# A change to a kernel

A Trainium2 kernel in Tile. Each change is traced through the code before it is run; then its result is given, and at the end why.

## The inputs

From the reference program:

~~~python
D_MODEL = 2048
BATCH = 1
SEQ = 256
DEPTH = 1
GRID_W = 64
CTX_LEN = 256
HEAD_DIM = 128
N_HEADS = D_MODEL // HEAD_DIM
HEADS_A = N_HEADS // 2
HEADS_B = N_HEADS - HEADS_A
KV_A = 2
KV_B = 2
WINDOW = 128
BLOCK = 128
FFN_HIDDEN = -(-8 * D_MODEL // 768) * 256
ROPE_THETA = 10000.0
EPS = 1e-6
ATTN_SCALE = HEAD_DIM ** -0.5
DN_ALPHA = (2.0 * DEPTH) ** 0.25
DN_BETA = (8.0 * DEPTH) ** -0.25
QA_W = HEADS_A * HEAD_DIM
KA_W = KV_A * HEAD_DIM
QB_W = HEADS_B * HEAD_DIM
KB_W = KV_B * HEAD_DIM
IN_WIDTH = QA_W + 2 * KA_W + QB_W + 2 * KB_W
IN_SPLITS = [QA_W, QA_W + KA_W, QA_W + 2 * KA_W, QA_W + 2 * KA_W + QB_W, QA_W + 2 * KA_W + QB_W + KB_W]
MIX_WIDTH = QA_W + QB_W
kernel_name = 'hybrid_window_sink_global_qknorm_dit_layer'
_drawn_inputs = setup_inputs
def setup_inputs(seed: int = 0) -> dict:
    key = jax.random.key(seed)
    ks = jax.random.split(key, 20)
    f32 = jnp.float32
    nrm = lambda k, shape, s: jax.random.normal(k, shape, f32) * s
    D, F, L = D_MODEL, FFN_HIDDEN, DEPTH
    return {
        'x': nrm(ks[0], (BATCH, SEQ, D), 1.0),
        'c': nrm(ks[1], (BATCH, D), 1.0),
        'ctx': nrm(ks[2], (BATCH, CTX_LEN, D), 1.0),
        'c_ctx': nrm(ks[3], (D,), 1.0),
        'w_ada': nrm(ks[4], (L, D, 6 * D), 0.3 * D ** -0.5),
        'b_ada': nrm(ks[5], (L, 6 * D), 0.02),
        'w_in': nrm(ks[6], (L, D, IN_WIDTH), D ** -0.5),
        'q_norm_g': 1.0 + nrm(ks[7], (L, HEAD_DIM), 0.02),
        'k_norm_g': 1.0 + nrm(ks[8], (L, HEAD_DIM), 0.02),
        'sink_logit': nrm(ks[9], (L, HEADS_A), 0.5),
        'w_out': nrm(ks[10], (L, MIX_WIDTH, D), DN_BETA * MIX_WIDTH ** -0.5),
        'ln1_g': 1.0 + nrm(ks[11], (L, D), 0.02),
        'ln1_b': nrm(ks[12], (L, D), 0.02),
        'w_gate': nrm(ks[13], (L, D, F), D ** -0.5),
        'w_up': nrm(ks[14], (L, D, F), D ** -0.5),
        'w_down': nrm(ks[15], (L, F, D), DN_BETA * F ** -0.5),
        'ln2_g': 1.0 + nrm(ks[16], (L, D), 0.02),
        'ln2_b': nrm(ks[17], (L, D), 0.02),
    }
def setup_inputs(seed=0):
    import zlib
    import numpy as np
    out = dict(_drawn_inputs(seed))
    spreads = {}
    factors = {'ctx': 8.0,
     'c_ctx': 6.478,
     'b_ada': 7.828,
     'w_in': 3.805,
     'q_norm_g': 8.0,
     'k_norm_g': 8.0,
     'sink_logit': 8.0,
     'w_out': 3.706,
     'ln1_g': 7.826,
     'ln1_b': 8.156,
     'ln2_g': 8.492,
     'ln2_b': 8.223}
    for name, (base, spread) in spreads.items():
        noise = np.random.default_rng([zlib.crc32(name.encode()), seed]).standard_normal(out[name].shape)
        drawn = base * np.exp(spread * noise) if base else spread * noise
        out[name] = __import__('jax').numpy.asarray(drawn.astype(out[name].dtype))
    for name, factor in factors.items():
        out[name] = (out[name] * factor).astype(out[name].dtype)
    return out
~~~

## The kernel

This version passes the check below. Parts that the changes do not touch are left out, as marked.

~~~python
import heapq
import math
from contextlib import ExitStack
import numpy as np
import concourse.bass as bass
import concourse.tile as tile
from concourse import mybir
from concourse._compat import with_exitstack
from concourse.masks import make_identity
F32 = mybir.dt.float32
F32R = mybir.dt.float32r
BF16 = mybir.dt.bfloat16
# ... lines 13 to 18 left out
P = 128
D = 2048
KD = D // P
SEQ = 256
CTX = 256
NT = SEQ // P
FFN = 5632
KF = FFN // P
HD = 128
GRID_W = 64
EPS = 1e-6
SCALE = HD ** -0.5
ALPHA = 2.0 ** 0.25
NB = 512
G4 = 4
SUB = 2
NBLK = 6 * D // NB
GROUPS = ((0, 1), (1, 1), (2, 2), (4, 4), (8, 8))
BLOCKS = (2, 0, 5, 1, 3, 4)
RAW_BUFS = 4
HL_BUFS = 4
ADA_BUFS = 2
# ... lines 41 to 46 stand in the diff
ONE_F = 3
SPLIT_F = 10
# ... lines 49 to 54 stand in the diff
    def __init__(self, *pools):
        self.pools, self.pool, self.left = pools, None, 0
class Step:
    pass
class Flow:
    ENGINES = ("SP", "PE", "ACT", "DVE", "POOL")
    SAME = {"SP": 0, "PE": 0, "ACT": 60, "DVE": 80, "POOL": 80}
    OTHER = {"SP": 2000, "PE": 270, "ACT": 90, "DVE": 90, "POOL": 150}
# ... lines 63 to 69 stand in the diff
        s.after = [a if isinstance(a, tuple) else (a, 0) for a in after if a is not None]
        s.rank = (self.at if at is None else at, len(self.steps))
        for b in give:
            b.left += 1
        self.steps.append(s)
        return s
    def lag(self, a, b):
        return (self.SAME if a.eng == b.eng else self.OTHER)[a.eng]
    def forward(self):
        room, free, back, order, now = dict(self.room), dict(self.begin), [], [], 0.0
        later, ready = ({e: [] for e in self.ENGINES} for _ in range(2))
        left = {b: b.left for s in self.steps for b in s.give}
        for s in self.steps:
            s.next, s.left, s.when = [], len(s.after), 0.0
        for s in self.steps:
            for a, early in s.after:
                a.next.append((s, early))
            if not s.left:
                heapq.heappush(later[s.eng], (0.0, s.rank, s))
        while len(order) < len(self.steps):
            while back and back[0][0] <= now:
                room[heapq.heappop(back)[1]] += 1
            moved = False
            for e in self.ENGINES:
# ... lines 94 to 97 left out
                for item in sorted(ready[e]):
                    s = item[1]
                    pools = [next((p for p in b.pools if room[p] > 0), None) for b in s.take]
                    if None in pools or any(room[p] < pools.count(p) for p in pools):
# ... lines 102 to 104 left out
                    for b, p in zip(s.take, pools):
                        b.pool = p
                        room[p] -= 1
# ... lines 108 to 128 left out
        return order, max(s.start + s.ns for s in self.steps)
    def backward(self, end):
        free = {e: end for e in self.ENGINES}
        later, ready = ({e: [] for e in self.ENGINES} for _ in range(2))
        left, by, start, now = {s: len(s.next) for s in self.steps}, {s: end for s in self.steps}, {}, end
        for s in self.steps:
            if not left[s]:
                heapq.heappush(later[s.eng], (-end, -(s.start + s.ns), s.rank, s))
        while len(start) < len(self.steps):
# ... lines 138 to 152 left out
                times = [free[e] for e in self.ENGINES if free[e] < now and (ready[e] or later[e])]
                now = max(times + [-later[e][0][0] for e in self.ENGINES if later[e] and -later[e][0][0] < now])
        return start
    def run(self):
        best, end = None, math.inf
        for _ in range(self.ROUNDS):
            order, last = self.forward()
            if not order:
                break
            if last < end:
                best, end = [(s, s.start, [b.pool for b in s.take]) for s in order], last
            late = self.backward(last)
# ... lines 165 to 174 stand in the diff
              rope_cos, rope_sin, out):
    nc = tc.nc
    x, c, cx = x[0], c, cx[0]
    w_ada, w_in, w_out, w_gate, w_up, w_down = (w[0] for w in (w_ada, w_in, w_out, w_gate, w_up, w_down))
    main = ctx.enter_context(tc.tile_pool(name="main", bufs=1))
    wraw = ctx.enter_context(tc.tile_pool(name="wraw", bufs=RAW_BUFS))
    whl = ctx.enter_context(tc.tile_pool(name="whl", bufs=HL_BUFS))
    acc_ps = ctx.enter_context(tc.tile_pool(name="acc_ps", bufs=4, space=PSUM))
    wk_ps = ctx.enter_context(tc.tile_pool(name="wk_ps", bufs=4, space=PSUM))
    def acc_bank():
        return acc_ps.tile([P, NB], F32, tag="acc", name="acc")
    def wk_bank():
        return wk_ps.tile([P, NB], F32, tag="wk", name="wk")
    def run(steps):
        for s in steps:
# ... lines 190 to 195 left out
    ident = main.tile([P, P], F32, tag="ident", name="ident")
    make_identity(nc, ident)
    fill(main, 416)
    xt = main.tile([P, NT, D], F32, tag="xt", name="xt")
    stats = main.tile([P, NT, 4, 6], F32, tag="stats", name="stats")
    def raw_tile():
        return wraw.tile([P, G4 * NB], F32, tag="raw", name="raw")
    def load_raw(w, k0, nk, c0, width):
        raw = raw_tile()
        rv = raw[:, : nk * width]
        nc.sync.dma_start(
            rv.rearrange("p (k n) -> p k n", k=nk),
            w[k0 * P : (k0 + nk) * P, c0 : c0 + width].rearrange("(k p) n -> p k n", p=P),
        )
        return rv
    def load_split(w, k0, c0, nk=G4, width=NB, spare=False):
        return split_raw(load_raw(w, k0, nk, c0, width), spare)
    def split_raw(raw, spare=False):
        parts = []
        for s in range(0, raw.shape[-1], SUB * NB):
            n = min(SUB * NB, raw.shape[-1] - s)
            if spare:
                both = wraw.tile([P, 2, SUB * NB], F32R, tag="raw", name="hilo")
                hi, lo = both[:, 0, :], both[:, 1, :]
# ... lines 220 to 222 left out
            nc.scalar.copy(hi[:, :n], raw[:, s : s + n])
            nc.vector.tensor_tensor(lo[:, :n], raw[:, s : s + n], hi[:, :n].bitcast(F32), op=ALU.subtract)
            parts += [(hi[:, j : j + NB], lo[:, j : j + NB]) for j in range(0, n, NB)]
        return parts
    def split(hi, lo, src):
        nc.scalar.copy(hi, src)
        nc.vector.tensor_tensor(lo, src, hi.bitcast(F32), op=ALU.subtract)
    def mm3(ps, xh, xl, w, first, last, seeded=False):
        nc.tensor.matmul(ps, lhsT=xh, rhs=w[0], start=first, stop=False, skip_group_check=seeded)
        nc.tensor.matmul(ps, lhsT=xh, rhs=w[1], start=False, stop=False, skip_group_check=seeded)
        nc.tensor.matmul(ps, lhsT=xl, rhs=w[0], start=False, stop=last, skip_group_check=seeded)
    def rsqrt_steps(ss, n, done):
        st = {}
        def first():
            v = ss()
            st["y"] = pa.tile([P, n], F32, tag="rs_y", name="rs_y", bufs=5)
            st["t"] = pa.tile([P, n], F32, tag="rs_t", name="rs_t", bufs=5)
            nc.vector.tensor_scalar(v, v, 1.0 / HD, EPS, op0=ALU.mult, op1=ALU.add)
            nc.vector.tensor_single_scalar(st["t"].bitcast(I32), v.bitcast(I32), 1, op=ALU.logical_shift_right)
            nc.vector.tensor_scalar(st["y"].bitcast(I32), st["t"].bitcast(I32), -1.0, float(0x5F3759DF),
                                    op0=ALU.mult, op1=ALU.add)
        def newton(i):
            y, t = st["y"], st["t"]
            nc.gpsimd.tensor_mul(t, y, y)
            nc.gpsimd.tensor_mul(t, t, ss())
            nc.gpsimd.tensor_scalar(t, t, -0.5, 1.5, op0=ALU.mult, op1=ALU.add)
            nc.gpsimd.tensor_mul(y, y, t)
            if i == 2:
                done(y)
        return [first] + [lambda i=i: newton(i) for i in range(3)]
    scratch = ctx.enter_context(tc.tile_pool(name="scratch", bufs=1, space=bass.MemoryType.DRAM))
    ea = ExitStack()
    pa = ea.enter_context(tc.tile_pool(name="pa", bufs=1))
    araw = ea.enter_context(tc.tile_pool(name="araw", bufs=ADA_BUFS))
# ... lines 257 to 266 stand in the diff
    nc.vector.memset(cs[:, : KD * 4 + 32], 0.0)
    nc.scalar.activation(
        cs[:, : KD * 4].rearrange("p (k s) -> p s k", s=4)[:, 2:4, :],
        cps[:, : 2 * KD].rearrange("p (s k) -> p s k", s=2),
        AF.Silu,
    )
    sel = main.tile([P, 4], F32, tag="sel", name="sel")
    nc.vector.reduce_sum(sel, ident.rearrange("p (j s) -> p s j", j=4)[:, 0:4, :], axis=AX.X)
# ... lines 275 to 283 stand in the diff
        w = ns * width
        nk = G4 * NB // w
        def step(g):
            if g == 0:
                st["a"] = first_sums(sums(), starts, width)
            raw = raw_tile()
            vector_load(raw, starts, width, g)
            for i in range(G4 * NB // min(w, 2 * NB)):
                vector_sum(raw, st["a"], w, g, i)
            if g == KD // nk - 1:
                done(st["a"])
        return [lambda g=g: step(g) for g in range(KD // nk)]
    def first_sums(a, starts, width):
        nc.gpsimd.memset(a, 0.0)
        first_bias(a, starts, width)
        return a
    def first_bias(a, starts, width):
        for i, c0 in enumerate(starts):
            nc.sync.dma_start(a[0:1, i * width : (i + 1) * width], b_ada[0:1, c0 : c0 + width])
    def vector_load(raw, starts, width, g):
        ns = len(starts)
        nk = G4 * NB // (ns * width)
        rv = raw.rearrange("p (k i n) -> p i k n", k=nk, i=ns)
        for i, c0 in enumerate(starts):
            nc.sync.dma_start(
                rv[:, i],
                w_ada[g * nk * P : (g + 1) * nk * P, c0 : c0 + width].rearrange("(k p) n -> p k n", p=P),
            )
    def vector_sum(raw, a, w, g, i):
        piece = min(w, 2 * NB)
        f = i * piece
        j, c = f // w, f % w
        nc.vector.scalar_tensor_tensor(a[:, c : c + piece], raw[:, f : f + piece],
                                       cs[:, 4 * (g * (G4 * NB // w) + j) + 2, None], a[:, c : c + piece],
                                       op0=ALU.mult, op1=ALU.add)
    def vector_sums(width):
        return main.tile([P, 2 * NB], F32, tag="adav", name="adav")[:, :width]
    def rows_from(sb, dst, s):
        ps = wk_bank()
        nc.tensor.matmul(ps, lhsT=ones, rhs=sb[:, s : s + NB], start=True, stop=True)
        return lambda: nc.scalar.copy(dst[:, s : s + NB], ps)
    def ada_rows(c0, dst, sums):
        def done(sb):
# ... lines 327 to 329 left out
    shc = pa.tile([P, KD, 2], F32, tag="shc", name="shc")
    scc = pa.tile([P, KD, 2], F32, tag="scc", name="scc")
# ... lines 332 to 339 left out
    sinkb = pa.tile([P, 8], F32, tag="sinkb", name="sinkb")
    nsink = pa.tile([P, 8], F32, tag="nsink", name="nsink")
    identb = pa.tile([P, P], BF16, tag="identb", name="identb")
    maskb = pa.tile([P, 2, P], BF16, tag="maskb", name="maskb")
# ... lines 344 to 364 left out
    fill(pa, 448)
    F = Flow({"raw": RAW_BUFS, "araw": ADA_BUFS, "hl": HL_BUFS, "acc": 4, "wk": 4, "b4": NB4, "t2k": T2K},
             {"SP": 2100.0, "PE": 3800.0, "ACT": 4300.0, "DVE": 4000.0, "POOL": 4000.0})
    pools = {"raw": wraw, "araw": araw}
    qacc = [[pa.tile([P, NB], F32, tag=f"q{gi}{t}", name="qacc") for t in range(NT)] for gi in range(4)]
    def b4(shape, dtype, name):
        return pa.tile(shape, dtype, tag="b4", name=name, bufs=NB4)
    def t2k(name, shape=(P, NB), dtype=F32):
        return pa.tile(list(shape), dtype, tag="t2k", name=name, bufs=T2K)
    kvacc = [[b4([P, 2, NB], F32, "kvacc") for _ in range(2)] for _ in range(2)]
    kv_room = [[Buf("b4") for _ in range(2)] for _ in range(2)]
    F.room["b4"] -= 4
    for room in kv_room[0] + kv_room[1]:
# ... lines 378 to 394 stand in the diff
            hl = Buf("b4" if spare else "hl")
            hl.rooms = [hl, Buf("b4")] if spare else [hl]
            def cast(hl=hl, s=s, n=n):
                if spare:
                    hl.hi, hl.lo = (b4([P, SUB * NB], F32R, c) for c in ("hi", "lo"))
                else:
                    hl.hi = whl.tile([P, SUB * NB], F32R, tag="hi", name="hi")
                    hl.lo = whl.tile([P, SUB * NB], F32R, tag="lo", name="lo")
                nc.scalar.copy(hl.hi[:, :n], raw.t[:, s : s + n])
            def rest(hl=hl, s=s, n=n):
                nc.vector.tensor_tensor(hl.lo[:, :n], raw.t[:, s : s + n], hl.hi[:, :n].bitcast(F32), op=ALU.subtract)
            a = F.add("ACT", 60 + 0.87 * n, cast, [ld], hl.rooms)
            b = F.add("DVE", 60 + 1.06 * n, rest, [a], give=[raw])
            pieces.append((hl, (a, b)))
        return pieces
    def flow_seed(ps, src, after):
        def fn():
            ps.t, ps.seeded = acc_bank(), True
            nc.scalar.copy(ps.t, src())
        return F.add("ACT", 475, fn, after, [ps])
    def flow_products(hl, deps, ready, cols, ps, xs, first, last, prev):
        seed = first and prev is not None
        def fn():
            if first and not seed:
                ps.t, ps.seeded = acc_bank(), False
            for i, (c, x) in enumerate(zip(cols, xs)):
                xh, xl = x()
                mm3(ps.t, xh, xl, (hl.hi[:, c : c + NB], hl.lo[:, c : c + NB]),
# ... lines 423 to 431 stand in the diff
        def fn(g, i, raw, k0, k1):
            if g == i == k0 == 0:
                bank.t = wk_bank()
            for c in range(k0, k1):
                k = g * nk + c
                j = k % 4
                nc.tensor.matmul(
                    bank.t[32 * j : 32 * j + 32, :width], lhsT=cs[:, 4 * k + 2 - 2 * i : 4 * k + 34 - 2 * i],
                    rhs=raw.t[:, c * width : (c + 1) * width],
                    start=(i == 0 and k < 4), stop=(i == 1 and k >= KD - 4),
# ... lines 442 to 448 stand in the diff
                def both(g=g, r0=r0, r1=r1):
                    fn(g, 0, r0, 0, nk)
# ... lines 451 to 458 stand in the diff
            sb.t = t2k("ada")
            nc.scalar.copy(sb.t[:, :width], bank.t[:, :width])
        def sums():
            ps.t = wk_bank()
            for j in range(ncol):
                nc.tensor.matmul(ps.t[:, 4 * j : 4 * j + 4], lhsT=sb.t[:, j * P : (j + 1) * P], rhs=sel, start=True, stop=True)
        def add(i):
            pv = ps.t[:, 0 : 4 * ncol].rearrange("p (j i s) -> p j i s", i=2, s=2)
            bs, bc = (bcol[:, k : k + ncol, None].to_broadcast([P, ncol, 2]) for k in (c0 // P, c0 // P + KD))
            if i == 0:
                nc.vector.tensor_tensor(shift, pv[:, :, 0, :], bs, op=ALU.add)
            else:
# ... lines 471 to 477 stand in the diff
        parts = [(k, min(n, G4)) for k in range(k0, k0 + n, G4)]
        each = (span[1] - span[0]) / len(parts)
        for i, (k, m) in enumerate(parts):
            flow_part(k, m, span[0] + i * each, each)
    def flow_part(k0, n, at, each):
        ns = KD * n * P // (G4 * NB)
        ats = [at + each * 0.8 * (i + 0.5) / ns for i in range(ns)]
# ... lines 485 to 493 stand in the diff
        F.at = at + 0.5 * each if k0 else -2.0
        ns = dma_ns(n * P * SEQ * 4, n * P * 4)
        loads = [F.add("SP", max(ns, 500), load_x), F.add("SP", max(ns, 500), load_cx, take=[cx_room])]
        for s in range(2):
            F.at = at + (0.8 + 0.1 * s) * each
            rooms = [Buf("b4"), Buf("b4")]
            u[k0, s] = rooms, []
            for j0 in range(0, n, 2):
                nj = min(2, n - j0)
                ps, uf = Buf("wk"), Buf("t2k")
                def flip(s=s, j0=j0, nj=nj, ps=ps):
                    ps.t = wk_bank()
                    for j in range(nj):
                        for t in range(2):
# ... lines 508 to 520 stand in the diff
                    nc.scalar.copy(rooms[0].t[:, j0 : j0 + nj, :], uf.t[:, :nj, :])
                def rest(rooms=rooms, j0=j0, nj=nj, uf=uf):
                    nc.vector.tensor_tensor(rooms[1].t[:, j0 : j0 + nj, :], uf.t[:, :nj, :],
# ... lines 524 to 534 stand in the diff
        kvi = {2: 0, 5: 1}.get(b)
        gi = {0: 0, 1: 1, 3: 2, 4: 3}.get(b)
        rows = range(2 if kvi is None else 4)
        accs = [Buf("acc") for r in rows]
        sums = [qacc[gi][r] if kvi is None else kvacc[kvi][r // 2][:, r % 2, :] for r in rows]
        ends = {r: flow_seed(accs[r], lambda r=r: sums[r], [evacs[b, r], chunks[0][0][1][0]]) for r in rows} if g >= SEED_G else {}
        done = 0
        for (hl, deps), cols in chunks:
            kk = k0 + done
            base = kk - (kk - k0) % G4
            for r in rows:
                rooms, steps = u[base, r // 2]
                j0 = kk - base
                def operand(j, rooms=rooms, r=r):
                    tt = slice((r % 2) * P, (r % 2) * P + P)
                    return rooms[0].t[:, j, tt], rooms[1].t[:, j, tt]
# ... lines 551 to 556 stand in the diff
            done += len(cols)
        for r in rows:
            eng = "ACT" if g >= SEED_G or g == 0 and not (r % 2 or b < 2) else "DVE"
            def evac(dst=sums[r], ps=accs[r], eng=eng):
                if eng == "ACT":
                    nc.scalar.copy(dst, ps.t)
                elif g > 0:
                    nc.vector.tensor_add(dst, dst, ps.t)
                else:
                    nc.vector.tensor_copy(dst, ps.t)
            evacs[b, r] = F.add(eng, 520 if eng == "ACT" else 710 if g < 3 else 615, evac, [ends[r], evacs.get((b, r))], give=[accs[r]])
    def flow_blocks(g, bs, where=("raw", "araw")):
        k0, n = GROUPS[g]
# ... lines 570 to 576 stand in the diff
        for b in bs:
            chunks = []
            for c in range(0, n, G4):
                F.at = bs[b] + 0.01 * c
                for piece in flow_weights(w_in, k0 + c, min(n, G4), b * NB, NB, where):
                    chunks.append((piece, [0, NB]))
            flow_block(g, b, chunks)
    def head_rms(srcs, nh, after, scale=None):
        n = len(srcs) * nh
        st = {}
        def square(i, h):
            if i == h == 0:
                st["ss"] = pa.tile([P, n], F32, tag="ss", name="ss", bufs=6)
            sq = pa.tile([P, HD], BF16, tag="sq", name="sq", bufs=2)
            nc.scalar.activation(sq, srcs[i][:, h, :], AF.Square, accum_out=st["ss"][:, i * nh + h : i * nh + h + 1])
        def done(y):
            if scale is not None:
                f = pa.tile([P, n], F32, tag="qsc", name="qsc", bufs=4)
                nc.gpsimd.tensor_scalar_mul(f, y, scale)
# ... lines 596 to 598 left out
        for i in range(len(srcs)):
            for h in range(nh):
                squares.append(F.add("ACT", 300, lambda i=i, h=h: square(i, h), [*after, *squares[:1]]))
        prev = squares
        for i, f in enumerate(rsqrt_steps(lambda: st["ss"], n, done)):
            prev = [F.add("POOL" if i else "DVE", 1300 if i else 720, f, prev)]
        return squares, prev[0], lambda i: st["y"][:, i * nh : (i + 1) * nh]
# ... lines 606 to 618 left out
    def flow_keys(w):
# ... lines 620 to 622 left out
        rooms = [Buf("b4"), Buf("b4")]
        kT[w] = rooms, []
        root = scale = None
        if w:
            _, root, scale = head_rms([part(r) for r in range(4)], 2, ev)
# ... lines 628 to 664 left out
    def flow_queries(gi):
        rooms = [Buf("b4"), Buf("b4")]
# ... lines 667 to 669 left out
        if gi >= 2:
            sq, root, scale = head_rms([q.rearrange("p (h d) -> p h d", d=HD) for q in qacc[gi]], 4, ev, SCALE)
# ... lines 672 to 701 left out
    def flow_attend(gi, at, each):
# ... lines 703 to 705 left out
        root, scale = rms.get(gi, (None, None))
        for p in range(4):
# ... lines 708 to 732 left out
            def power(i, t=t, h0=h0, st=st, banks=banks, probs=probs):
                probs[i].t = t2k("pr")
                nc.scalar.activation(probs[i].t, banks[i].t, AF.Exp, bias=st["nm"][:, i : i + 1],
                                     scale=SCALE if gi < 2 else scale(t)[:, h0 + i : h0 + i + 1],
# ... lines 737 to 755 left out
            def get(pT=pT, st=st):
                pT.t = b4([P, 4, 2, P], F32, "pT")
                nc.sync.dma_start(pT.t.rearrange("p a h x -> p (a h x)"), st["hd"].rearrange("r i a x -> (r i) (a x)"))
            def values(pT=pT, o_ps=o_ps):
                o_ps.t = wk_bank()
                pv = pT.t.rearrange("p a h (k q) -> p k (a h) q", k=4)
                for k in range(4):
                    v = kvacc[w][k // 2][:, k % 2, (2 + kb) * HD : (3 + kb) * HD]
                    nc.tensor.matmul(o_ps.t[:, : 2 * P].rearrange("p (g q) -> p g q", q=32), lhsT=v, rhs=pv[:, k],
                                     start=k == 0, stop=k == 3)
# ... lines 766 to 806 left out
        ps = wk_bank()
# ... lines 808 to 817 left out
    def folded_columns(sb, n):
        if not grp:
            grp.append(pb.tile([P, 32], F32, tag="grp", name="grp"))
# ... lines 821 to 827 left out
        ps = wk_bank()
# ... lines 829 to 831 left out
    def second_modulation(g, sums):
        def done(sb):
# ... lines 834 to 839 left out
    def flow_vector(starts, width, a, span):
        w = len(starts) * width
        nk = G4 * NB // w
        F.at = span[0] - 20
        last = F.add("POOL", 2000, lambda: nc.gpsimd.memset(a, 0.0))
        last = F.add("SP", 500 * len(starts), lambda: first_bias(a, starts, width), [last, start])
        for g in range(KD // nk):
            F.at = span[0] + (span[1] - span[0]) * g / (KD // nk)
            room = Buf("araw")
            def load(g=g, room=room):
                room.t = araw.tile([P, G4 * NB], F32, tag="raw", name="raw")
                vector_load(room.t, starts, width, g)
            ld = F.add("SP", dma_ns(P * G4 * NB * 4, 2048), load, [start], take=[room])
            for i in range(G4 * NB // min(w, 2 * NB)):
                last = F.add("DVE", 1215, lambda g=g, i=i, room=room: vector_sum(room.t, a, w, g, i), [ld, last], give=[room])
        F.at = span[1]
# ... lines 856 to 886 left out
    def flow_out(gs, n, by_tile=False):
        accs = [Buf("acc") for _ in range(NT)]
        at, F.at = F.at, F.at - (AHEAD if by_tile else 0)
        pieces = [(gi, i, piece) for gi in gs for i, piece in enumerate(flow_weights(w_out, gi * 4, G4, n * NB, NB, W, by_tile))]
        F.at = at
        first = pieces[0][2][1][0]
        ends = {t: flow_seed(accs[t], lambda t=t: outacc[n, t], [outs[n, t], first]) for t in range(NT)} if gs[0] else {}
        def products(gi, i, piece, t):
            hl, deps = piece
            rooms, ready = oT[gi]
            def operand(j):
                return rooms[0].t[:, j, t * P : (t + 1) * P], rooms[1].t[:, j, t * P : (t + 1) * P]
            xs = [lambda j=2 * i + c: operand(j) for c in range(2)]
            ends[t] = s = flow_products(hl, deps, ready[t][2 * i : 2 * i + 2], [0, NB], accs[t], xs,
                                        (gi, i) == (gs[0], 0), (gi, i) == (gs[-1], 1), ends.get(t))
            for m in rooms:
                m.left += 1
                s.give.append(m)
        if by_tile:
            for t in range(NT):
                for p in pieces:
                    products(*p, t)
        else:
            for p in pieces:
                for t in range(NT):
                    products(*p, t)
        def finish(t):
            ps = accs[t]
            sl = slice(n * NB, (n + 1) * NB)
            def copy():
                if gs[0] == 0:
                    outacc[n, t] = pa.tile([P, NB], F32, tag=f"q{n}{t}", name="oacc")
                nc.scalar.copy(outacc[n, t], ps.t)
            def gate():
                nc.vector.tensor_mul(outacc[n, t], ps.t, g1b[:, sl])
            def base():
                nc.vector.scalar_tensor_tensor(xt[:, t, sl], xt[:, t, sl], ALPHA, outacc[n, t], op0=ALU.mult, op1=ALU.add)
            def spread():
                nc.vector.bn_stats(stats[:, t, n, :], xt[:, t, sl])
            if gs[-1] < 3:
                outs[n, t] = F.add("ACT", 475, copy, [ends[t], ropes[n, t]], give=[ps])
                return
            a = F.add("DVE", 710, gate, [ends[t], gates[n]], give=[ps])
            a = F.add("DVE", 710, base, [(a, 80)])
# ... lines 931 to 945 stand in the diff
    flow_inputs(0, (0.0, 0.0))
    T = 18.0
    last = len(GROUPS) - 1
    start = F.add("SP", 0, lambda: None, at=1e5)
    F.at = 150.0
    a = F.add("SP", 2500, const_loads, [start])
    tables = F.add("POOL", 6000, const_tables, [a])
    for g in range(last):
        n = GROUPS[g][1]
        dur = 10.9 * n + 4.0 * GROUPS[g + 1][1]
        if g == 0:
            bs = (8.0, 9.0)
        elif n == 1:
            bs = (T, T + dur)
        else:
            weight = [2, 1, 2, 1, 1, 1]
            bs = {b: T + dur * sum(weight[:i]) / 8 for i, b in enumerate(BLOCKS)}
# ... lines 963 to 966 left out
    start.after = [(last_load[0], 0)]
# ... lines 968 to 971 left out
    slot = 8.8
    for i, b in enumerate((1, 3, 4)):
        bs[b] = T + i * 2.3 * slot
    W = ("raw",)
    flow_blocks(last, {b: bs[b] for b in (2, 0, 5, 1, 3, 4)}, W)
    F.at = T - 20
    flow_keys(0)
    flow_queries(0)
    F.at = T - 4
    flow_attend(0, T, slot)
    F.at = T + 2.5 * slot
    flow_queries(1)
    F.at = T + 3 * slot
    flow_keys(1)
    flow_attend(1, T + 4 * slot, slot)
    F.at = T + 6.5 * slot
    flow_queries(2)
    flow_attend(2, T + 8 * slot, slot)
    F.at = T + 10 * slot
    flow_queries(3)
    flow_attend(3, T + 12 * slot, slot)
    TO = T + 6.8 * slot
# ... lines 994 to 996 left out
    F.at = T + 6 * slot
    def rows_of_gate(last_sum):
        res = []
        for n in range(4):
            st = {}
            def fn(n=n, st=st):
                st["copy"] = rows_from(g1b, g1b, n * NB)
            room = Buf("wk")
# ... lines 1005 to 1008 left out
    at = TO
    for (gs, n), ln in zip(first_outs, lens):
        F.at = at
# ... lines 1012 to 1014 left out
        F.at = END + 11 * n
        flow_out((2, 3), n, n == 3)
    F.at = T
# ... lines 1018 to 1027 left out
    ln_ready = F.add("DVE", 160, lambda: nc.vector.tensor_copy(lcol, lroom.t[:, : 2 * KD]), [a], give=[lroom])
# ... lines 1029 to 1038 left out
    bank1, prev = Buf("wk"), None
    for g in range(4):
        F.at = END + 25
        raw, ld = flow_load(w_ada, g * 4, 4, 3 * D + NB, NB)
        ld.after, ld.left = [(m0_sum, 2400)], 1
        F.at = END + 45
        def m1_sums(g=g, raw=raw):
            if g == 0:
                bank1.t = wk_bank()
            for j in range(4):
                nc.tensor.matmul(bank1.t[32 * j : 32 * j + 32, :], lhsT=cs[:, 4 * (g * 4 + j) + 2 : 4 * (g * 4 + j) + 34],
                                 rhs=raw.t[:, j * NB : (j + 1) * NB], start=g == 0, stop=g == 3)
        prev = F.add("PE", 900, m1_sums, [ld, prev], [bank1] if prev is None else [], [raw])
    st1 = {}
    def m1_copy():
        st1["sb"] = main.tile([P, 2 * NB], F32, tag="adav", name="adav1")[:, :NB]
        nc.scalar.copy(st1["sb"], bank1.t)
    def second_shifts(sb):
        ps = wk_bank()
# ... lines 1058 to 1060 left out
        bs = bcol[:, 3 * KD + 4 : 3 * KD + 8, None].to_broadcast([P, 4, 2])
        nc.vector.tensor_tensor(sh2[:, 4:8, :], pv[:, :, 0, :], bs, op=ALU.add)
    def second_scales(sb):
        ps = folded_columns(sb, 4)
        nc.vector.tensor_scalar_add(sc2[:, 4:8, 0], ps[:, :4], 1.0)
    def scalars(t):
        norm[t] = ln_scalars(t)
        normalise(0, t)
    def z_flip(t, kk):
        ps = wk_bank()
        for j in range(2):
            nc.tensor.transpose(ps[:, j * P : (j + 1) * P], xt[:, t, (kk + j) * P : (kk + j + 1) * P], ident)
        zbanks[t, kk] = ps
    zbanks = {}
    F.at = END + 50
    first_gate = flow_weights(w_gate, 0, G4, 0, NB, W)
# ... lines 1077 to 1082 stand in the diff
    F.run()
    ea.close()
    pb = ctx.enter_context(tc.tile_pool(name="pb", bufs=1, reuse_waits="tile"))
    u2h = pb.tile([P, KD, SEQ], F32R, tag="u2h", name="u2h")
    u2l = pb.tile([P, KD, SEQ], F32R, tag="u2l", name="u2l")
    hTh = [pb.tile([P, 4, SEQ], F32R, tag=f"hTh{f}", name="hTh") if f < KF // 4 - SPLIT_F else None for f in range(KF // 4)]
    hTl = [pb.tile([P, 4, SEQ], F32R, tag=f"hTl{f}", name="hTl") if f < KF // 4 - SPLIT_F else None for f in range(KF // 4)]
    def z_part(kk):
        ps = wk_bank()
        for j in range(2):
            for t in range(NT):
                nc.tensor.transpose(ps[:, (j * 2 + t) * P : (j * 2 + t + 1) * P],
                                    xt[:, t, (kk + j) * P : (kk + j + 1) * P], ident)
        uf = pb.tile([P, 2, SEQ], F32, tag="t2k", name="uf2", bufs=4)
        for j in range(2):
            nc.scalar.activation(uf[:, j, :], ps[:, j * SEQ : (j + 1) * SEQ], AF.Identity,
                                 bias=mB[:, kk + j : kk + j + 1], scale=mA[:, kk + j : kk + j + 1])
        nc.scalar.copy(u2h[:, kk : kk + 2, :], uf)
        nc.vector.tensor_tensor(u2l[:, kk : kk + 2, :], uf, u2h[:, kk : kk + 2, :].bitcast(F32), op=ALU.subtract)
    def residual_base(n):
# ... lines 1103 to 1107 left out
        for t in range(NT):
            nc.vector.scalar_tensor_tensor(xt[:, t, sl], xt[:, t, sl], ALPHA, lg, op0=ALU.mult, op1=ALU.mult)
            nc.vector.scalar_tensor_tensor(xt[:, t, sl], lb, ALPHA, xt[:, t, sl], op0=ALU.mult, op1=ALU.add)
# ... lines 1111 to 1135 left out
    def get(hd, hf):
        nc.sync.dma_start(hf, hd.rearrange("r i a x -> (r i) (a x)"))
# ... lines 1138 to 1165 left out
    for f in range(SPLIT_F):
        spills.append([pb.tile([P, NT, NB], F32, tag=f"hT{c}{KF // 4 - SPLIT_F + f}", name="spill") for c in "hl"])
        for i, w_ in enumerate((w_gate, w_up)):
            st = {}
            def step(g, f=f, i=i, w_=w_, st=st):
# ... lines 1171 to 1180 left out
    def z_rest(t, kk):
        ps = zbanks[t, kk]
        tt = slice(t * P, (t + 1) * P)
        uf = pb.tile([P, 2, SEQ], F32, tag="t2k", name="uf2", bufs=4)[:, :, :P]
        for j in range(2):
            nc.scalar.activation(uf[:, j, :], ps[:, j * P : (j + 1) * P], AF.Identity,
                                 bias=mB[:, kk + j : kk + j + 1], scale=mA[:, kk + j : kk + j + 1])
# ... lines 1188 to 1191 left out
        ps = firsts[i][t]
# ... lines 1193 to 1274 left out
    def down_steps(n, accs, together=1):
# ... lines 1276 to 1280 left out
        def step(g):
# ... lines 1282 to 1291 left out
    def last_steps():
# ... lines 1293 to 1305 left out
        def step(g):
# ... lines 1307 to 1332 left out
    for n in range(4):
        steps = down_steps(n, [acc_bank() for _ in range(NT)]) if n < 3 else last_steps()
# ... lines 1335 to 1350 left out
def kernel(**inputs):
# ... lines 1352 to 1358 left out
    def add(name, a):
        arrays[f"in_{name}_dram"] = a
        args.append(nc.dram_tensor(f"in_{name}_dram", a.shape, _mybir.dt.from_np(a.dtype), kind="ExternalInput").ap())
# ... lines 1362 to 1366 left out
    for i, (shape, dtype) in enumerate(_OUTS):
        dt = _mybir.dt.from_np(_np.dtype(dtype))
        args.append(nc.dram_tensor(f"out_{i}_dram", shape, dt, kind="ExternalOutput").ap())
# ... lines 1370 to 1374 left out
~~~

## The check

Each version is built for the chip and then run in the instruction-level simulator with its race detector on. The run must end, and the outputs must be finite and agree with the reference within bounds. A version can fail by a data race, a semaphore race, a deadlock, NaN or inf, wrong values, a read of memory that it has not written, or a refusal by the build. The simulator fills memory that was never written with NaN and refuses most reads of bytes that still belong to an earlier tile. Tile gives a tile its slot at its first write; tiles of one tag take their slots in the order in which the code first writes them, while other ready work may be reordered; a deadlock over slots is found when the kernel is built.

## Change 1, to the kernel above

~~~diff
--- before.py
+++ after.py
@@ -41,6 +41,7 @@
 NB4 = 18
 T2K = 5
 WARM = 56
+WARMS = (32, 33, 35, 36, 37, 38, 39, 40, 41)
 SLACK = 2500
 AHEAD = 14
 EARLY_G = 2
@@ -49,6 +50,7 @@
 LAG_S = 2
 PUT, GET, PLACE = 6, 8, 9
 TAIL = 3
+PULL = 11
 SEED_G = 4
 LANDING = 4500, 2500
 class Buf:
@@ -63,7 +65,7 @@
     AGAIN = 1300
     ROUNDS = 8
     def __init__(self, room, begin):
-        self.room, self.begin, self.steps, self.at = dict(room), begin, [], 0.0
+        self.room, self.begin, self.steps, self.at, self.pulls = dict(room), begin, [], 0.0, []
     def add(self, eng, ns, fn, after=(), take=(), give=(), at=None):
         s = Step()
         s.eng, s.ns, s.fn, s.take, s.give = eng, ns, fn, take, give
@@ -165,10 +167,26 @@
             for i, s in enumerate(self.steps):
                 s.rank = (late[s], i)
         assert best, "no step can start"
+        rooms, then, count, done = {}, {}, {}, set()
         for s, s.start, pools in best:
-            for b, b.pool in zip(s.take, pools):
+            rooms[s] = pools
+        for trigger, steps in self.pulls:
+            if isinstance(trigger, tuple):
+                of, i = trigger
+                trigger = [s for s, _, _ in best if s in of][i]
+            then.setdefault(trigger, []).extend(steps)
+        held = {s for steps in then.values() for s in steps}
+        def emit(s):
+            done.add(s)
+            for b, b.pool in zip(s.take, rooms[s]):
                 pass
             s.fn()
+            for n in then.get(s, ()):
+                emit(n)
+        for s, _, _ in best:
+            if s not in held:
+                emit(s)
+        assert len(done) == len(best), "a pulled step has no trigger"
 @with_exitstack
 def dit_layer(ctx: ExitStack, tc: tile.TileContext, x, c, cx, c_ctx, w_ada, b_ada, w_in, q_norm_g,
               k_norm_g, sink_logit, w_out, ln1_g, ln1_b, w_gate, w_up, w_down, ln2_g, ln2_b,
@@ -257,10 +275,19 @@
     region = tc.manual_schedule(engines={ET.DVE, ET.Activation, ET.PE, ET.Pool, ET.SP})
     region.__enter__()
     crow = pa.tile([2 * KD, P], F32, tag="crow", name="crow")
-    nc.sync.dma_start(crow[0:KD, :], c.rearrange("o (k p) -> (o k) p", p=P))
-    nc.sync.dma_start(crow[KD : 2 * KD, :], c_ctx.rearrange("(k p) -> k p", p=P))
+    nc.scalar.dma_start(crow[0:KD, :], c.rearrange("o (k p) -> (o k) p", p=P))
+    nc.scalar.dma_start(crow[KD : 2 * KD, :], c_ctx.rearrange("(k p) -> k p", p=P))
     brow = pa.tile([6 * KD, P], F32, tag="brow", name="brow")
-    nc.sync.dma_start(brow, b_ada.rearrange("o (n p) -> (o n) p", p=P))
+    cx0 = pa.tile([P, 2, NB], F32, tag="b4", name="cxt", bufs=NB4)
+    nc.scalar.dma_start(xt[:, :, :P], x[:, :P].rearrange("(t p) d -> p t d", p=P))
+    nc.scalar.dma_start(cx0[:, :, :P], cx[:, :P].rearrange("(t p) d -> p t d", p=P))
+    nc.scalar.dma_start(brow, b_ada.rearrange("o (n p) -> (o n) p", p=P))
+    def warm(wps, n):
+        for _ in range(n):
+            nc.tensor.matmul(wps, lhsT=ident, rhs=ident, start=True, stop=True)
+    wps = Buf("wk")
+    wps.t = wk_bank()[:, :P]
+    warm(wps.t, 5)
     cps = wk_bank()
     nc.tensor.transpose(cps[:, : 2 * KD], crow, ident[: 2 * KD, : 2 * KD])
     cs = main.tile([P, 72 * 4], F32, tag="cs", name="cs")
@@ -275,9 +302,10 @@
     ones = main.tile([P, P], F32, tag="ones", name="ones")
     nc.gpsimd.memset(ones, 1.0)
     bcol = main.tile([P, 6 * KD], F32, tag="bcol", name="bcol")
-    bps = wk_bank()
-    nc.tensor.transpose(bps[:, : 6 * KD], brow, ident[: 6 * KD, : 6 * KD])
-    nc.scalar.copy(bcol, bps[:, : 6 * KD])
+    def bias_columns():
+        bps = acc_bank()
+        nc.tensor.transpose(bps[:, : 6 * KD], brow, ident[: 6 * KD, : 6 * KD])
+        nc.scalar.copy(bcol, bps[:, : 6 * KD])
     def ada_vector_steps(starts, width, sums, done):
         st = {}
         ns = len(starts)
@@ -378,17 +406,30 @@
         room.pool = "b4"
     def dma_ns(nbytes, row):
         return nbytes / (390 if row >= 2048 else 340 if row >= 1024 else 290)
-    def flow_load(w, k0, nk, c0, width, where=("raw", "araw")):
+    def flow_load(w, k0, nk, c0, width, where=("raw", "araw"), cut=1, small=False):
         room = Buf(*where)
         def fn():
+            if small:
+                room.t = b4([P, 2 * NB], F32, "raw1")[:, : nk * width]
+                nc.sync.dma_start(room.t, w[k0 * P : (k0 + 1) * P, c0 : c0 + width])
+                return
+            if cut > 1:
+                room.t = pools[room.pool].tile([P, G4 * NB], F32, tag="raw", name="raw")
+                for q in range(0, nk, nk // cut):
+                    n = nk // cut
+                    nc.sync.dma_start(
+                        room.t[:, q * width : (q + n) * width].rearrange("p (k n) -> p k n", k=n),
+                        w[(k0 + q) * P : (k0 + q + n) * P, c0 : c0 + width].rearrange("(k p) n -> p k n", p=P),
+                    )
+                return
             room.t = pools[room.pool].tile([P, G4 * NB], F32, tag="raw", name="raw")[:, : nk * width]
             nc.sync.dma_start(
                 room.t.rearrange("p (k n) -> p k n", k=nk),
                 w[k0 * P : (k0 + nk) * P, c0 : c0 + width].rearrange("(k p) n -> p k n", p=P),
             )
         return room, F.add("SP", dma_ns(nk * width * P * 4, width * 4), fn, take=[room])
-    def flow_weights(w, k0, nk, c0, width=NB, where=("raw", "araw"), spare=False):
-        raw, ld = flow_load(w, k0, nk, c0, width, where)
+    def flow_weights(w, k0, nk, c0, width=NB, where=("raw", "araw"), spare=False, small=False):
+        raw, ld = flow_load(w, k0, nk, c0, width, where, small=small)
         pieces = []
         for s in range(0, nk * width, SUB * NB):
             n = min(SUB * NB, nk * width - s)
@@ -423,9 +464,10 @@
                     first and not seed and i == 0, last and i == len(cols) - 1, ps.seeded)
         after = [deps[0], (deps[1], 200), ready[0], (ready[1], 400), prev]
         return F.add("PE", 681 * len(cols), fn, after, [ps] if first and not seed else [], list(hl.rooms))
-    last_load = []
+    last_load, lead = [], {}
     def flow_columns(c0, ncol, shift, scale, ats, at):
         width = ncol * P
+        n1 = ncol == 1
         nk = G4 * NB // width
         ns = KD // nk
         bank, prev = Buf("wk"), None
@@ -442,7 +484,7 @@
                 )
         for g in range(ns):
             F.at = ats[g]
-            (r0, l0), (r1, l1) = (flow_load(w_ada, g * nk, nk, c0 + i * D, width) for i in range(2))
+            (r0, l0), (r1, l1) = (flow_load(w_ada, g * nk, nk, c0 + i * D, width, cut=1 if c0 else 4) for i in range(2))
             last_load[:] = [l1]
             ns1 = nk / 4 * (40 + 1.67 * width)
             if c0:
@@ -451,8 +493,16 @@
                     fn(g, 1, r1, 0, nk)
                 prev = F.add("PE", 2 * ns1 + 420, both, [l0, l1, prev], [bank] if g == 0 else [], [r0, r1])
             else:
-                prev = F.add("PE", ns1, lambda g=g, r=r0: fn(g, 0, r, 0, nk), [l0, prev], [bank] if g == 0 else [], [r0])
-                prev = F.add("PE", ns1, lambda g=g, r=r1: fn(g, 1, r, 0, nk), [l1, prev], [], [r1])
+                def quarters(i, r):
+                    for q in range(4):
+                        fn(0, i, r, 4 * q, 4 * q + 4)
+                        if q < 3:
+                            warm(wps.t, 1 + i)
+                prev = F.add("PE", ns1, lambda r=r0: quarters(0, r), [l0, prev], [bank] if g == 0 else [], [r0])
+                lead["sum"] = prev
+                prev = F.add("PE", ns1, lambda r=r1: quarters(1, r), [l1, prev], [], [r1])
+            if n1:
+                lead[c0, "both"] = prev
         F.at = at
         sb, ps = Buf("t2k"), Buf("wk")
         def copy():
@@ -471,7 +521,10 @@
                 nc.vector.scalar_tensor_tensor(scale, pv[:, :, 1, :], 1.0, bc, op0=ALU.add, op1=ALU.add)
         a = F.add("ACT", 60 + 0.9 * width, copy, [prev], [sb], [bank])
         b = F.add("PE", 224 * ncol, sums, [a], [ps], [sb])
-        return a, [F.add("DVE", 160, lambda i=i: add(i), [b], give=[ps]) for i in range(2)]
+        adds = [F.add("DVE", 160, lambda i=i: add(i), [b], give=[ps]) for i in range(2)]
+        if n1:
+            lead[c0, "copy"], lead[c0, "sums"], lead[c0, "adds"] = a, b, adds
+        return a, adds
     u = {}
     def flow_inputs(g, span):
         k0, n = GROUPS[g]
@@ -485,9 +538,14 @@
         copy, ready = flow_columns(k0 * P, n, shc[:, k0 : k0 + n, :], scc[:, k0 : k0 + n, :], ats, at + 0.8 * each)
         cx_room = Buf("b4")
         def load_x():
+            if k0 == 0:
+                return
             nc.sync.dma_start(xt[:, :, k0 * P : (k0 + n) * P],
                               x[:, k0 * P : (k0 + n) * P].rearrange("(t p) d -> p t d", p=P))
         def load_cx():
+            if k0 == 0:
+                cx_room.t = cx0
+                return
             cx_room.t = b4([P, 2, NB], F32, "cxt")
             nc.sync.dma_start(cx_room.t[:, :, : n * P],
                               cx[:, k0 * P : (k0 + n) * P].rearrange("(t p) d -> p t d", p=P))
@@ -508,13 +566,25 @@
                             f = (j0 + j) * P
                             src = xt[:, t, k0 * P + f : k0 * P + f + P] if s == 0 else cx_room.t[:, t, f : f + P]
                             nc.tensor.transpose(ps.t[:, (j * 2 + t) * P : (j * 2 + t + 1) * P], src, ident)
-                def modulate(j, s=s, j0=j0, ps=ps, uf=uf):
+                    if s == 1 and k0 == 0:
+                        bias_columns()
+                def modulate(j, s=s, j0=j0, ps=ps, uf=uf, rooms=rooms):
                     if j == 0:
                         uf.t = t2k("uf", (P, 2, SEQ))
                     k = k0 + j0 + j
+                    if n == 1:
+                        rooms[0].t = b4([P, 4, SEQ], F32R, "uh")
+                        rooms[1].t = b4([P, 4, SEQ], F32R, "ul")
+                        nc.scalar.activation(rooms[0].t[:, 0, :], ps.t[:, :SEQ], AF.Identity,
+                                             bias=shc[:, k, s : s + 1], scale=scc[:, k, s : s + 1])
+                        nc.vector.tensor_scalar(uf.t[:, 0, :], ps.t[:, :SEQ], scc[:, k, s : s + 1], shc[:, k, s : s + 1],
+                                                op0=ALU.mult, op1=ALU.add)
+                        return
                     nc.scalar.activation(uf.t[:, j, :], ps.t[:, j * SEQ : (j + 1) * SEQ], AF.Identity,
                                          bias=shc[:, k, s : s + 1], scale=scc[:, k, s : s + 1])
                 def cast(rooms=rooms, j0=j0, nj=nj, uf=uf):
+                    if n == 1:
+                        return
                     if j0 == 0:
                         rooms[0].t = b4([P, 4, SEQ], F32R, "uh")
                         rooms[1].t = b4([P, 4, SEQ], F32R, "ul")
@@ -524,11 +594,14 @@
                                             rooms[0].t[:, j0 : j0 + nj, :].bitcast(F32), op=ALU.subtract)
                 p = F.add("PE", 205 * nj, flip, [loads[s], copy if k0 else None], [ps], [cx_room] if s else [],
                           at=None if k0 else -1.0)
+                flip_step = p
                 for j in range(nj):
                     p = F.add("ACT", 460, lambda j=j, f=modulate: f(j), [p] + ready, [uf] if j == 0 else [], [ps])
                 a = F.add("ACT", 60 + 240 * nj, cast, [p, *(c for c, _ in u[k0, s][1])], rooms if j0 == 0 else [])
                 b = F.add("DVE", 60 + 330 * nj, rest, [a], give=[uf])
                 u[k0, s][1].append((a, b))
+                if n == 1:
+                    lead[k0 * P, s] = flip_step, p, b
     evacs = {}
     def flow_block(g, b, chunks):
         k0, ng = GROUPS[g]
@@ -551,6 +624,8 @@
                 xs = [lambda j=j0 + i, f=operand: f(j) for i in range(len(cols))]
                 ends[r] = flow_products(hl, deps, steps[j0 // 2], cols, accs[r], xs, done == 0,
                                         done + len(cols) == ng, ends.get(r))
+                if k0 == 0:
+                    lead.setdefault("products", []).append(ends[r])
                 for m in rooms:
                     m.left += 1
                     ends[r].give.append(m)
@@ -570,7 +645,9 @@
         if n == 1:
             for i, (b0, m) in enumerate(((2, 1), (0, 2), (3, 2), (5, 1))):
                 F.at = bs[0] + (bs[1] - bs[0]) * i / 4
-                piece, = flow_weights(w_in, k0, 1, b0 * NB, m * NB, where)
+                piece, = flow_weights(w_in, k0, 1, b0 * NB, m * NB, where, small=k0 == 0)
+                if k0 == 0:
+                    lead["w", i] = piece[1]
                 for j in range(m):
                     flow_block(g, b0 + j, [(piece, [j * NB])])
             return
@@ -931,15 +1008,10 @@
             outs[n, t] = F.add("DVE", 710, spread, [(a, 80)])
         for t in range(NT):
             finish(t)
-    def warm(wps, n):
-        for _ in range(n):
-            nc.tensor.matmul(wps, lhsT=ident, rhs=ident, start=True, stop=True)
     nc.vector.tensor_copy(identb, ident)
-    wps = Buf("wk")
     def warm_step(i):
-        if i == 0:
-            wps.t = wk_bank()[:, :P]
-        warm(wps.t, 1)
+        if i in WARMS:
+            warm(wps.t, 1)
     warms = [None]
     for i in range(WARM):
         warms.append(F.add("PE", 225, lambda i=i: warm_step(i), [warms[-1]], [wps] if i == 0 else [], [wps], at=1e6))
@@ -1077,6 +1149,16 @@
     first_up = flow_weights(w_up, 0, G4, 0, NB, W)
     F.at = END + 20
     a = F.add("DVE", 3300, lambda: scalars(0), [(outs[n, 0], 80) for n in range(4)])
+    (flip0, mod0, rest0), (flip1, mod1, rest1) = (lead[0, s] for s in range(2))
+    (w0, l0), (w1, l1) = (lead["w", i] for i in range(2))
+    F.pulls.append((lead["sum"], [flip0, flip1]))
+    F.pulls.append((lead[0, "adds"][1], [w0, mod0, l0, rest0, mod1, rest1, w1, l1]))
+    (flip0, mod0, rest0), (flip1, mod1, rest1) = (lead[P, s] for s in range(2))
+    made = lead["products"]
+    F.pulls.append(((made, PULL), [lead[P, "both"]]))
+    F.pulls.append(((made, PULL + 1), [lead[P, "copy"]]))
+    F.pulls.append(((made, PULL + 2), [lead[P, "sums"], *lead[P, "adds"], flip0, flip1]))
+    F.pulls.append(((made, PULL + 3), [mod0, rest0, mod1, rest1]))
     zroom = [Buf("wk"), Buf("wk")]
     for i in range(2):
         F.add("PE", 210, lambda i=i: z_flip(0, 2 * i), [a], [zroom[i]])
~~~

### Trace

1. Hunks in order.
   - `WARMS`, `PULL = 11`: constants.
   - `Flow`: `self.pulls`. `run` holds the listed steps and emits them after a trigger.
   - Prologue: `crow`, `brow`, the first 128 columns of `xt` and a new `cx0` (tag "b4") are loaded by `nc.scalar.dma_start`. `wps` takes a "wk" bank and five matmuls.
   - `bias_columns()` is deferred and uses an "acc" bank.
   - `flow_load`: `cut` (four DMAs) and `small` (a "b4" tile `raw1`).
   - `flow_columns`: `quarters` for `c0 == 0`; `lead` entries.
   - `flow_part`: at `k0 == 0` the loads issue no DMA; for `n == 1`, `modulate` writes the hi part directly.
   - `flow_block`, `flow_blocks`: record products and pieces; `small=k0 == 0`.
   - `warm_step` acts only for `WARMS`.
   - The tail adds six pulls.

2. Prologue operands. The `xt` and `cx0` destinations have 128 partitions and slices [P, 2, 128]. The sources `x[:, :P].rearrange("(t p) d -> p t d", p=P)` have t = 2. Plain copies from ACT are HWDGE and legal, by the Trainium skill's DMA page. `cx0` is [P, 2, 512] F32, 4096 bytes, equal to the other "b4" tiles. Does any step read its columns past 128? `flip` reads `cx_room.t[:, t, f : f + P]` with f = 0 only, because n = 1.

3. Cut load. At `c0 = 0`, width = 128, nk = 2048/128 = 16, cut = 4. q = 0 writes columns 0..511 from rows 0..511, q = 4 writes 512..1023, and q = 12 writes 1536..2047 from rows 1536..2047. The tile is covered exactly once. `quarters` with q = 3 reads c = 12..15, columns 1536..2047.

4. Accumulation in `quarters`. For i = 0, q = 0, k = 0..3 start quadrants j = 0..3 once each. Quarters 1..3 accumulate, i = 1 accumulates, and k = 12..15 stop. The condition `g == i == k0 == 0` allocates `bank.t` only at i = 0, q = 0. The warm matmuls between them use `start=True`; could that clear the bits of `bank`? The PSUM page limits the clear to the bank and quadrants written, and `wps.t` is a live tile in its own bank. The last `cs` slice for i = 0 is 62..93, inside the 96 columns cleared by the memset.

5. Small loads. The widths are 512, 1024, 1024, 512 with nk = 1. `b4([P, 2 * NB], F32, "raw1")[:, : nk * width]` matches `w[k0 * P : (k0 + 1) * P, c0 : c0 + width]`. The cast and subtract read `raw.t[:, 0:n]` with n = width, fully loaded.

6. "b4" accounting. The planner charges these loads to "raw"/"araw", while the real slots come from "b4". At the start the real live set is `cx0` 1, `raw1` 4, u of group 0 4, `kvacc` 4: 13 of 18. Group 1 adds cx 1 and u 4, making 18. Could group 2 arrive while `raw1` is live? `raw1` is freed by its cast and subtract, which need only the load and one of four "hl" rooms; group 0 has exactly four pieces. Group 2's column weights follow two 1 MiB loads of group 1 on SP. `cx0` is freed by `flip1` early. The excess is absorbed: a later writer waits for readers whose own inputs were loaded before it.

7. `bias_columns`. Who writes `bcol` before its first printed reader, `add`? It runs inside `flip1`, pulled by `lead["sum"]`. The `adds` descend from the second `quarters` step, which depends on `lead["sum"]`, so `bcol` is written first in emission. `brow` was loaded in the prologue. The "acc" bank is unknown to the planner, but its one reader is emitted at once, before any product, and it is then free.

8. "wk" banks. Real order: `wps`, `cps`, `bank`, `flip0`, `flip1`. `cps` is read by the Silu in the prologue, so four are live. `sums` then needs a bank; `copy` of `bank` is its predecessor, so the fourth slot returns. The group 1 bank is held to after the twelfth product; by then the modulations of group 0 have read both flip banks, because products depend on them. `wps` is last touched at index 41 of the warm chain. That chain is PE filler at 225 ns a step from 3800 ns, about 9 us plus interruptions. In the plan, step 0 begins as soon as PE is idle, so the bank is charged almost from the start.

9. New modulation. `activation(rooms[0].t[:, 0, :], ps.t[:, :SEQ], ...)` writes F32R to SBUF. DVE `tensor_scalar` reads the same PSUM bank with two F32 pointer scalars of one dtype: scale times x plus shift. A same-bank ACT and DVE read raises a collision if unordered; Tile serializes same-bank pairs across engines. `rest` subtracts hi from `uf`, giving lo. A last-bit difference between engines lands in lo, so hi + lo equals the DVE value closely. `rest` reads `[:, 0:1]`, both written. `cast` is empty for n = 1, so its place relative to the pulled `rest` does not matter.

10. Pulls of group 0. `[w0, mod0, l0, rest0, mod1, rest1, w1, l1]` follow `adds[1]`. Is `adds[0]` emitted before it? Both have the same input and cost, on DVE, with `adds[0]` first in rank; the backward key `-(s.start+s.ns)` puts the later step last again. Are the weights loaded? SP spends about 1 us on the two empty loads and 7.2 us on the two ada loads from 2100, so the first w_in loads begin near 10.3 and 11.0 us. `adds[1]` comes near 14 us after the 2000 ns lag and the PE, ACT, PE chain. Every product needs `rest0` or `rest1` in the plan, after `adds[1]`, so no product precedes its pulled inputs.

11. `flip1` needs `cx_room.t = cx0`, set by `load_cx`, yet the trigger `lead["sum"]` has no dependency on `load_cx`. In the first round `F.at = -2.0` ranks it before the weight loads at about 0, so it comes first on SP. In later rounds ranks come from `backward`. If both ada loads preceded it, it would start near 9.3 us and the trigger near 7.7 us, and the attribute would be missing. `backward` pushes with the forward end time as key, which tends to keep forward order on a saturated SP, but its main loop is left out. This remains a possibility, not a finding.

12. Pulls of group 1. `made` has 4 + 4 + 2·4 = 16 products, so indices 11..14 exist. Group 1's column step is emitted after index 11. Its two loads start at about 14 and 18 us, before the twelfth product near 22 us. `both`, `copy`, `sums`, `adds`, flips, then modulations keep dependency order. Could a group 1 product be emitted before index 14? Its w_in loads are ranked from T = 32.9 and follow the ada loads, near 21 us plus 2 us landing plus the split, while the fifteenth product is near 24 us on PE. Group 0 ranks first there, so the order holds narrowly.

13. Raw slots of group 1 stay occupied until the pulled `both`. A later SP load may wait for it; `both` and the twelve products before it need only earlier loads, so no cycle closes.

14. Weighing. Data flow, shapes, flags and banks close on printed lines. The riskiest new accesses are the pulled `flip1` read of `cx_room.t`, which rests on the -2.0 rank, and the pulled group 1 chain, which rests on plan timing. Neither is shown to break; `emit` and its assertion cover every held step. The forecast is a pass, with the residual risk in planner order and slots.

Verdict before the run: it passes the check (chance of passing: 72 in 100).

### Result

The version passed the check.

## Why change 1 passed

A near version deadlocked:

~~~text
DeadlockException: Deadlock detected!
Tile wk_186 (needed by I-187, InstMatmult from kernel.py::307) is waiting for a slot of tag 'wk' (without tag= or offset=, a tile's tag is its name) of pool 'wk_ps' (bufs=4); all of that tag's slots are held by wk_160, wk_180, wk_183, wk_96.
If the tiles on a line above must be live at the same time, raise bufs= for their tag or give some of them another tag.
  line 1452, in kernel: with _tile.TileContext(nc) as tc:
~~~

From that version to this one:

~~~diff
--- before.py
+++ after.py
@@ -304,5 +304,5 @@
     bcol = main.tile([P, 6 * KD], F32, tag="bcol", name="bcol")
     def bias_columns():
-        bps = wk_bank()
+        bps = acc_bank()
         nc.tensor.transpose(bps[:, : 6 * KD], brow, ident[: 6 * KD, : 6 * KD])
         nc.scalar.copy(bcol, bps[:, : 6 * KD])
~~~

The tightest place is the PSUM pool "wk", with `bufs=4`. `F.pulls.append((lead["sum"], [flip0, flip1]))` emits both flips between the two `quarters` steps. At the end of `flip1` four "wk" tiles are live: `wps` (allocated in the prologue and used by later warm steps), the column-sum `bank`, and the two flip banks. `cps` is already finished.

`bias_columns()` runs at the end of `flip1`. With `bps = acc_bank()` it takes a free "acc" slot, and its copy releases that slot. The next "wk" request is in `sums`, after `copy` has read `bank`.

The near version took `wk_bank()` there. Its message says that `wk_186`, needed by I-187, an `InstMatmult`, waits while `wk_160`, `wk_180`, `wk_183` and `wk_96` hold every slot. The printed hunk places that instruction at the `nc.tensor.transpose(bps...)` line. The four holders are likely `bank`, the two flip banks and `wps`.

None can be released. `bank` needs the second `quarters`, which stands behind the transpose on PE; the flip banks need `modulate`, which needs `adds`, which read `bcol`; later warms stand behind on PE too. The rule that a tag has only `bufs` live tiles comes from the message and the code. The build finds the cycle, so nothing reaches a chip.

The trace in hindsight. The forecast was right. Steps 7 and 8 decided it: the separate "acc" bank and its immediate reader, then four live "wk" tiles with `bank` released by `copy` before `sums`. They stopped short of saying that a fifth "wk" tile inside `flip1` would close a cycle, and step 14 ranked other accesses as riskiest. The result settles the doubts of steps 11 and 12 for this build: `cx_room.t` was set, and the group 1 pulls came in a workable order. Those steps, with step 10 on `adds[0]`, rested on planner loops partly left out and on estimated times. Step 6's "b4" total of 18 also held without deadlock.

To carry over. When a step that allocates a PSUM bank is moved into a hand-ordered PE stream, count the live tiles of its tag at that exact point, long-lived warm-up banks included, and, if they hold every slot, check that at least one of them is released without work queued behind it.
